# A change to a kernel

A Trainium2 kernel in raw Bass. Each change is traced through the code before it is run; then its result is given, and at the end why.

## The inputs

From the reference program:

~~~python
D_MODEL = 1024
BATCH = 1
SEQ = 256
DEPTH = 2
A_HEADS = 8
A_HEAD_DIM = 64
A_WIDTH = A_HEADS * A_HEAD_DIM
DILATED_PATTERNS = ((128, 1), (512, 4), (2048, 16))
A_HALF_STEPS = 64
A_BLOCK = 64
REL_BUCKETS = 32
REL_MAX_DISTANCE = 1024
B_HEADS = 4
B_KEY_DIM = 128
B_VAL_DIM = 256
B_K_WIDTH = B_HEADS * B_KEY_DIM
B_V_WIDTH = B_HEADS * B_VAL_DIM
B_GATE_RANK = 16
B_GATE_NORMALIZER = 16.0
C_HEADS = 12
C_HEAD_DIM = 128
C_WIDTH = C_HEADS * C_HEAD_DIM
MIX_WIDTH = A_WIDTH + B_V_WIDTH
AB_IN_WIDTH = 3 * A_WIDTH + 2 * B_K_WIDTH + B_V_WIDTH + 2 * B_GATE_RANK + MIX_WIDTH
C_IN_WIDTH = 5 * C_WIDTH
CHUNK = 32
N_EVEN = (DEPTH + 1) // 2
N_ODD = DEPTH // 2
NORM_EPS = 1e-5
DEEPNORM_ALPHA = (2 * DEPTH) ** 0.25
DEEPNORM_BETA = (8 * DEPTH) ** -0.25
DN_HEADS = 8
DN_DK = 64
DN_DV = 64
DN_CHUNK = 64
CONV_W = 4
DN_QKV = DN_HEADS * (2 * DN_DK + DN_DV)
NSA_HEADS = 8
NSA_GROUPS = 2
NSA_HPG = NSA_HEADS // NSA_GROUPS
NSA_DH = 64
CMP_LEN = 32
CMP_STRIDE = 16
SEL_LEN = 64
def setup_inputs(seed=0):
    out = dict(first_inputs(seed))
    for name, value in second_inputs(seed + 1).items():
        if name != "x":
            out[name + "_2"] = value
    return out
def setup_inputs(seed=0):
    import zlib
    import numpy as np
    out = dict(_drawn_inputs(seed))
    spreads = {}
    factors = {'gla_gate_up': 2.699,
     'gla_gate_bias': 4.956,
     'gla_norm': 7.85,
     'hgrn_lower_bounds': 8.0,
     'hgrn_norm': 8.0,
     'rel_bias': 8.0,
     'b_ada_2': 3.366,
     'norm_mix_2': 2.7,
     'dn_norm_2': 6.5,
     'cmp_pos_2': 7.676,
     'q_norm_2': 8.0,
     'k_norm_2': 8.0,
     'norm_ffn_2': 4.588}
    for name, (base, spread) in spreads.items():
        noise = np.random.default_rng([zlib.crc32(name.encode()), seed]).standard_normal(out[name].shape)
        drawn = base * np.exp(spread * noise) if base else spread * noise
        out[name] = jnp.asarray(drawn.astype(out[name].dtype))
    for name, factor in factors.items():
        out[name] = (out[name] * factor).astype(out[name].dtype)
    return out
~~~

## The kernel

This version passes the check below. Parts that the changes do not touch are left out, as marked.

~~~python
from contextlib import ExitStack
import numpy as np
import concourse.bass as bass
from concourse import mybir
F32 = mybir.dt.float32
I32 = mybir.dt.int32
U8 = mybir.dt.uint8
U32 = mybir.dt.uint32
ALU = mybir.AluOpType
ACT = mybir.ActivationFunctionType
AX = mybir.AxisListType
P = 128
S = 256
NT = S // P
D = 1024
KC = D // P
DEPTH = 2
A_HEADS, A_DIM = 8, 64
# ... lines 19 to 31 left out
DIST = 2 * S
# ... lines 33 to 41 left out
FFN = 3584
N_EXP = 8
GROUPS = FFN // 512
SLOTS = 7
MIX_SLOTS = 4
SLOT = 4096
# ... lines 48 to 55 left out
C_BEFORE, C_ONE, C_SLOT = C_BLK + P, C_BLK + 2 * P, C_BLK + 3 * P
# ... lines 57 to 102 left out
def network(nc, I, const_f, const_m, const_hot, const_times, out, upto=9):
    ctx = ExitStack()
    with ctx:
        def sb(name, shape, dt=F32):
            return ctx.enter_context(nc.sbuf_tensor(name, shape, dt))
        sems = {}
        def sem(name):
            if name not in sems:
                sems[name] = ctx.enter_context(nc.semaphore(name))
            return sems[name]
        X = sb("X", [P, NT, D])
        HT = sb("HT", [P, KC, S])
        RING = sb("RING", [P, SLOTS * SLOT])
        PROJ = sb("PROJ", [P, 5120])
        MODB = sb("MODB", [P, 3 * D])
# ... lines 118 to 124 stand in the diff
        router_w = sb("router_w", [P, KC, N_EXP])
        PSA = ctx.enter_context(nc.psum_tensor("PSA", [P, 2, 1024], F32))
        PSB = ctx.enter_context(nc.psum_tensor("PSB", [P, 4, 512], F32))
        SCR = RING[:, MIX_SLOTS * SLOT:SLOTS * SLOT]
# ... lines 129 to 131 left out
        squares = SCR[:, 11776:12032]
        lr_w = SCR[:, 12032:12288].rearrange("p (k n) -> p k n", k=KC)
        bias_dram = nc.dram_tensor("bias_by_distance", [A_HEADS, DIST], F32, kind="Internal")
        ident = CF[:, C_ID:C_ID + P]
# ... lines 136 to 142 stand in the diff
        gate_bias = keep(8)
        lower = keep(24).rearrange("p (l h) -> p l h", l=2)
        lb = keep(12)
        omlb = keep(12)
        items = []
        def item(src, slot=None):
            n = len(items)
            mixer = [i for i in items if i[1] < MIX_SLOTS]
            if slot is None:
                slot = (mixer[-1][1] + 1) % MIX_SLOTS if mixer else 0
# ... lines 153 to 155 left out
        def columns(w, c0, n, slot=None):
            return item(w[:, c0:c0 + n].rearrange("(k p) n -> p k n", p=P), slot)
        def rows(w, r0, slot=None):
            return item(w[r0:r0 + 512, :].rearrange("(k p) n -> p k n", p=P), slot)
        def view(n):
            src, slot, _, _ = items[n]
            p, a, b = src.shape
            return RING[0:p, slot * SLOT:slot * SLOT + a * b].rearrange("p (a b) -> p a b", a=a)
# ... lines 164 to 170 left out
        L2 = []
        for l in range(DEPTH):
            w_in, ada = I["w_in_2"][l], I["w_ada_2"][l]
            L2.append(dict(
# ... lines 175 to 179 left out
                cmp=item(I["w_cmp1_2"][l].rearrange("k (l d) e -> d (k l) e", d=NSA_D)),
                mg=[columns(w_in, 3368 + 512 * j, 512) for j in range(4)],
                oa=rows(I["w_oa_2"][l], 0),
                ob=rows(I["w_ob_2"][l], 0),
                out=[rows(I["w_out_2"][l], 512 * j) for j in range(2)],
                ada_f=[columns(ada, 512 * j, 512) for j in range(6, 12)],
# ... lines 186 to 196 stand in the diff
            return len(row_list) - 1
        R_GLA = row(I["gla_norm"][0:1, :])
        R_LN = [[row(I["ln_gain"][0:1, :]), row(I["ln_bias"][0:1, :])]]
        R_HGRN = [row(I["hgrn_norm"][0:1, 512 * g:512 * g + 512]) for g in range(3)]
        R_LN.append([row(I["ln_gain"][1:2, :]), row(I["ln_bias"][1:2, :])])
# ... lines 202 to 212 left out
        def phase(eng, name):
            k = phases.setdefault(eng, 0) + 1
            phases[eng] = k
            eng.drain().then_inc(sem("phase"), 1)
            eng.wait_ge(sem("phase"), 3 * k)
        def wait_item(pe, n):
            pe.wait_ge(sem(f"slot_loaded{items[n][1]}"), 16 * (items[n][3] + 1))
# ... lines 220 to 224 left out
        def project_tokens(pe, n, cols=512):
# ... lines 226 to 229 left out
            W = view(n)
# ... lines 231 to 234 left out
            mm.then_inc(sem("item_used"), 1)
        def project_features(pe, n):
# ... lines 237 to 240 left out
            W = view(n)
# ... lines 242 to 245 left out
            mm.then_inc(sem("item_used"), 1)
        def take(act, n, dst, func=ACT.Copy, scale=1.0, cols=512, tokens=True):
            k = pair_of("act")
            act.wait_ge(sem("item_used"), n + 1)
            src = PSA[:, k % 2, :].rearrange("p (a b) -> p a b", a=2 if tokens else 4)[:, :, 0:cols]
            act.activation(dst, src, func, scale=scale).then_inc(sem("pair_taken"), 1)
        def skip_pairs(eng, n):
            pairs[eng] = pairs.get(eng, 0) + n
        turns = {}
        def pe_turn(pe, src, n_chunks, name):
            for g in range(n_chunks // 2):
# ... lines 257 to 264 left out
                mm.then_inc(sem("turned"), 1)
        def take_turned(eng, dst, n_chunks):
            for g in range(n_chunks // 2):
                k = turns.setdefault("take", 0)
                turns["take"] = k + 1
                eng.wait_ge(sem("turned"), k + 1)
# ... lines 271 to 443 left out
        def update(c, V):
            at = 512 * (c % 2) + V * (c // 4)
# ... lines 446 to 514 left out
        def pe_out(pe, its, YT):
            for n, it in enumerate(its):
                wait_item(pe, it)
                W = view(it)
# ... lines 519 to 524 left out
                mm.then_inc(sem("item_used"), 1)
        def dve_layer_norm(dve, its, layer):
            dve.wait_ge(sem("item_used"), its[-1] + 1)
# ... lines 528 to 630 left out
        def act_first(act):
            act.dma_start(CF[:, :], const_f).then_inc(sem("tables"), 16)
            act.dma_start(PROJ[:, 0:M_BYTES], const_m).then_inc(sem("masks_loaded"), 16)
            for dst, src in ((hot_sb, const_hot), (rel_sb[:, :], I["rel_bias"]), (times_sb, const_times)):
                act.dma_start(dst, src).then_inc(sem("bias_tables"), 16)
# ... lines 636 to 647 left out
            act.activation(lrT[:, :, :], PSB[0:16, 0:2, 0:S], ACT.Copy).then_inc(sem("lr_taken"), 1)
# ... lines 649 to 664 left out
        def dve_first(dve):
# ... lines 666 to 678 left out
            for t in range(NT):
                for par in range(2):
                    rs = att_rs[:, t * A_HEADS + par:(t + 1) * A_HEADS:2]
                    dst = Y3[:, t, 0:512].rearrange("p (h o e) -> p h o e", o=2, e=64)[:, :, par, :]
# ... lines 683 to 712 left out
        def pool_first(pool):
            for n, src in enumerate(row_list):
                if n >= 2:
                    pool.wait_ge(sem("row_used"), n - 1)
                pool.dma_start(row_at(n), src.broadcast_to([P, src.shape[1]])).then_inc(sem(f"row_loaded{n % 2}"), 16)
# ... lines 718 to 720 left out
        def pe_second(pe):
            pe_turn(pe, X, KC, "x")
            pe.wait_ge(sem("turned_taken"), KC + MC // 2)
# ... lines 724 to 733 left out
            pe.wait_ge(sem("turned_taken"), KC + MC)
# ... lines 735 to 796 left out
        def need(eng, name):
            k = asked.get((eng, name), 0) + 1
            asked[eng, name] = k
            eng.wait_ge(sem(name), k)
# ... lines 801 to 825 left out
        sums2 = [keep(16) for _ in range(2)]
        cw = keep(16)
        logits = keep(16).rearrange("p (t e) -> p t e", t=NT)
        top8 = keep(16).rearrange("p (t e) -> p t e", t=NT)
        top_i = keep(16).rearrange("p (t e) -> p t e", t=NT)
# ... lines 831 to 839 stand in the diff
        state_sb = sb("state_sb", [P, 4, DN_D])
        CB = HT[:, :, 0:P]
        H2 = PROJ[:, 0:2 * D].rearrange("p (t f) -> p t f", t=NT)
# ... lines 843 to 885 left out
        YM2 = SCR[:, 5120:7168].rearrange("p (t f) -> p t f", t=NT)
        YMT = SCR[:, 7168:9216].rearrange("p (c t) -> p c t", c=8)
        ACC = PROJ[:, 2 * D:4 * D].rearrange("p (t f) -> p t f", t=NT)
# ... lines 889 to 899 stand in the diff
            for n in its:
                wait_item(dve, n)
                W = view(n)
                dve.tensor_scalar(W[:, 0, :], W[:, 0, :], cT[:, 0:1], None, ALU.mult)
# ... lines 904 to 907 left out
        def pe_ada(pe, its):
            need(pe, "c_spread")
            for m in range(3):
# ... lines 911 to 913 left out
                for hf in range(2):
                    n = its[2 * m + hf]
                    wait_item(pe, n)
                    W = view(n)
# ... lines 918 to 921 left out
                    pe.matmul(PSA[:, k % 2, 512 * hf:512 * hf + 512], ONES, W[:, 0, :], start=False, stop=True)\
                        .then_inc(sem("item_used"), 1)
            need(pe, "h_ready")
            pe_turn(pe, H2, KC, "h")
            pe.wait_ge(sem("turned_taken"), turns["pe"])
        def act_ada(act, its):
# ... lines 928 to 932 left out
            for m in range(3):
                k = pair_of("act")
                act.wait_ge(sem("item_used"), its[2 * m + 1] + 1)
                act.activation(MODB[:, D * m:D * m + D], PSA[:, k % 2, :], ACT.Copy).then_inc(sem("pair_taken"), 1)
        def dve_ada(dve, its, rws):
            dve.memset(ONES, 1.0)
            dve.tensor_copy(CB, cT.unsqueeze(2).broadcast_to([P, KC, P])).then_inc(sem("c_spread"), 1)
# ... lines 940 to 958 left out
            dve.tensor_tensor(H2, H2, m0.unsqueeze(1).broadcast_to([P, NT, D]), ALU.add).then_inc(sem("h_ready"), 1)
# ... lines 960 to 964 left out
        def dve_positions(dve):
            dve.tensor_copy(pos_f, pos_i.bitcast(I32))
            dve.drain()
            ang, turn = SCR[:, 4096:4192].rearrange("p (g f) -> p g f", g=3), SCR[:, 4192:4384].rearrange("p (k g f) -> p k g f", k=2, g=3)
# ... lines 969 to 973 left out
            for k in range(2):
# ... lines 975 to 978 left out
                src = ang
                for part in two_pi:
                    dve.scalar_tensor_tensor(trig[k], turn[:, k], -part, src, ALU.mult, ALU.add)
                    dve.drain()
                    src = trig[k]
# ... lines 984 to 996 left out
        def pe_delta(pe, l):
            L = L2[l]
# ... lines 999 to 1008 left out
            for t in range(NT):
                for g in range(3):
# ... lines 1011 to 1015 left out
                    mm.then_inc(sem("turned"), 1)
# ... lines 1017 to 1093 left out
        def act_delta(act, l):
            L = L2[l]
# ... lines 1096 to 1163 left out
                    dve.wait_ge(sem("turned"), k + 1)
# ... lines 1165 to 1272 left out
        def pe_nsa(pe, l):
            L = L2[l]
# ... lines 1275 to 1287 left out
            W = view(L["cmp"])
# ... lines 1289 to 1297 left out
            mm.then_inc(sem("item_used"), 1)
            need(pe, "cmp_hidden")
            w2 = cmp_prm[:, l, 64:192].rearrange("p (k e) -> p k e", k=2)
# ... lines 1301 to 1348 left out
        def act_nsa(act, l):
            L = L2[l]
# ... lines 1351 to 1358 left out
            act.wait_ge(sem("item_used"), L["cmp"] + 1)
# ... lines 1360 to 1372 left out
            act.activation(KCT, PSB[:, 0, 0:30], ACT.Copy).then_inc(sem("kc_taken"), 1)
# ... lines 1374 to 1377 left out
            act.activation(PCT.rearrange("p t g q -> p (t g q)"), PSB[:, 2, :], ACT.Copy).then_inc(sem("cmp_ptaken"), 1)
# ... lines 1379 to 1382 left out
        def dve_nsa(dve, l):
# ... lines 1384 to 1453 left out
            dve.tensor_tensor(s3, s3, cmp_m.unsqueeze(2).broadcast_to([P, 16, 15]), ALU.subtract).then_inc(sem("cmp_scored"), 1)
# ... lines 1455 to 1465 left out
            gate = nsa_gate.rearrange("p t h k -> p (t h) k")
# ... lines 1467 to 1487 left out
        def pe_join(pe, l):
            L = L2[l]
            pe_turn(pe, OB, 4, "ob")
            for n, src in ((L["oa"], OAT), (L["ob"], OBT)):
                if src is OBT:
                    pe.wait_ge(sem("turned_taken"), turns["pe"])
# ... lines 1494 to 1497 left out
            pe.wait_ge(sem("turned_taken"), turns["pe"])
# ... lines 1499 to 1502 left out
        def dve_join(dve, l):
            L = L2[l]
            take_turned(dve, OBT, 4)
            ps = PSA[:, :, :]
            dve.wait_ge(sem("item_used"), L["oa"] + 1)
# ... lines 1508 to 1510 left out
            dve.wait_ge(sem("item_used"), L["ob"] + 1)
# ... lines 1512 to 1517 left out
            dve.wait_ge(sem("item_used"), L["out"][1] + 1)
# ... lines 1519 to 1541 left out
        def dve_router(dve):
# ... lines 1543 to 1553 left out
            place = CF[:, C_EXP:C_EXP + N_EXP]
            dve.drain()
            for t in range(NT):
                dve.tensor_scalar(chosen1, place, top8[:, t, 0:1], None, ALU.is_equal)
                dve.drain()
                dve.scalar_tensor_tensor(chosen[:, t, :], place, top8[:, t, 1:2], chosen1, ALU.is_equal, ALU.add)
                dve.drain()
            dve.drain().then_inc(sem("chosen"), 1)
            need(dve, "top_exp")
            dve.tensor_scalar(top_w[:, :, 0], top_w[:, :, 1], 1.0, None, ALU.add)
            dve.drain()
# ... lines 1565 to 1722 stand in the diff
            dve.drain()
            dve.tensor_tensor(X[:, :, :], X[:, :, :], ACC, ALU.add)
            phase(dve, "ffn done")
        PAIRS_BEFORE = 10 + 15
        def pe_block2(pe):
            for l in range(DEPTH):
                pe_ada(pe, L2[l]["ada"])
                pe_delta(pe, l)
                pe_nsa(pe, l)
                pe_join(pe, l)
# ... lines 1733 to 1751 stand in the diff
                act_ada(act, L2[l]["ada"])
                act_delta(act, l)
                act_nsa(act, l)
                act_join(act, l)
# ... lines 1756 to 1770 stand in the diff
            for l in range(DEPTH):
                dve_ada(dve, L2[l]["ada"][l:], R_MIX[l])
                dve_delta(dve, l)
                dve_nsa(dve, l)
                dve_join(dve, l)
# ... lines 1776 to 1794 stand in the diff
                  (up_w[:, :, :], I["gla_gate_up"][0].rearrange("d r n -> r d n"))]
        for d in range(2):
            consts.append((gate_bias[:, 4 * d:4 * d + 4], I["gla_gate_bias"][0, d].rearrange("(h p) -> p h", p=P)))
            consts.append((lower[:, d, :], I["hgrn_lower_bounds"][d].rearrange("(h p) -> p h", p=P)))
        N_CONST = len(consts)
        later = [(cT, I["c_2"][0].rearrange("(k p) -> p k", p=P)),
# ... lines 1801 to 1819 left out
        def _(sp):
            sp.dma_start(X[:, :, :], I["x"][0].rearrange("(t p) f -> p t f", p=P)).then_inc(sem("x_loaded"), 16)
            free = 0
# ... lines 1823 to 1850 stand in the diff
        @block.gpsimd
        def _(pool):
            for dst, src in consts:
                pool.dma_start(dst, src, allow_slow_non_contiguous=True).then_inc(sem("consts"), 16)
# ... lines 1855 to 1857 left out
            src = bass.AP(tensor=bias_dram, offset=1, ap=[[1, P], [DIST, A_HEADS], [1, 3 * P]])
            pool.dma_start(bias_t, src).then_inc(sem("bias_spread"), 16)
            pool.memset(pos_i.bitcast(I32), 0)
            pool.drain()
            for dst, src in later:
                pool.dma_start(dst, src, allow_slow_non_contiguous=True).then_inc(sem("later"), 16)
            pool_first(pool)
        @block.scalar
        def _(act):
# ... lines 1867 to 1870 left out
        def _(dve):
# ... lines 1872 to 1876 left out
        def _(pe):
# ... lines 1878 to 1893 left out
~~~

## The check

Each version is built for the chip and then run in the instruction-level simulator with its race detector on. The run must end, and the outputs must be finite and agree with the reference within bounds. A version can fail by a data race, a semaphore race, a deadlock, NaN or inf, wrong values, a read of memory that it has not written, or a refusal by the build. The simulator fills memory that was never written with NaN and refuses most reads of bytes that still belong to an earlier tile.

## Change 1, to the kernel above

~~~diff
--- before.py
+++ after.py
@@ -118,7 +118,7 @@
         ROW = sb("ROW", [P, 2 * D])
         CF = sb("CF", [P, C_FLOATS])
         CM = sb("CM", [P, M_BYTES], U8)
-        small = sb("small", [P, 1664])
+        small = sb("small", [P, 1792])
         norm_rows = sb("norm_rows", [P, DEPTH, 5, 64])
         cmp_prm = sb("cmp_prm", [NSA_D, DEPTH, 192])
         ab_w = sb("ab_w", [P, 2, KC, 16])
@@ -136,7 +136,7 @@
         at = [0]
         def keep(n):
             at[0] += n
-            assert at[0] <= 1664
+            assert at[0] <= 1792
             return small[:, at[0] - n:at[0]]
         stat = keep(64)
         stats6 = keep(24)
@@ -186,11 +186,20 @@
             ))
             if l == 0:
                 w1, w3, w2 = I["w1_dense_2"][0], I["w3_dense_2"][0], I["w2_dense_2"][0]
-            else:
-                w1, w3, w2 = I["w1_moe_2"][0, 0], I["w3_moe_2"][0, 0], I["w2_moe_2"][0, 0]
-            L2[l]["ffn"] = [(columns(w1, 512 * g, 512, (3 * g) % SLOTS), columns(w3, 512 * g, 512, (3 * g + 1) % SLOTS),
-                             rows(w2, 512 * g, (3 * g + 2) % SLOTS)) for g in range(GROUPS)]
-        PER_EXPERT = 3 * GROUPS
+                L2[l]["ffn"] = [(columns(w1, 512 * g, 512, (3 * g) % SLOTS), columns(w3, 512 * g, 512, (3 * g + 1) % SLOTS),
+                                 rows(w2, 512 * g, (3 * g + 2) % SLOTS)) for g in range(GROUPS)]
+        PAIRS_OF_EXPERTS = N_EXP // 2
+        CAP = (P, P // 2)
+        turn_items = []
+        for g in range(GROUPS):
+            for which in range(2):
+                turn_items += [(which, "gate", g), (which, "up", g)] + ([(which, "down", g - 1)] if g else [])
+        turn_items += [(which, "down", GROUPS - 1) for which in range(2)]
+        PER_TURN = len(turn_items)
+        turn_at = {what: j for j, what in enumerate(turn_items)}
+        STATIC = len(items)
+        slot_loads = [sum(1 for i in items if i[1] == slot) for slot in range(SLOTS)]
+        assert PER_TURN % SLOTS == 0
         row_list = []
         def row(src):
             row_list.append(src)
@@ -831,9 +840,14 @@
         top_w = keep(4).rearrange("p (t e) -> p t e", t=NT)
         chosen = keep(2 * N_EXP).rearrange("p (t e) -> p t e", t=NT)
         chosen1 = keep(N_EXP)
-        TURN_COLS = 2 * N_EXP + 1
-        t_weight = keep(NT * TURN_COLS).rearrange("p (t n) -> p t n", t=NT)
-        t_place = keep(NT * TURN_COLS).rearrange("p (t n) -> p t n", t=NT)
+        TURN_COLS = N_EXP + 1
+        t_weight = [keep(NT * TURN_COLS).rearrange("p (t n) -> p t n", t=NT) for _ in range(2)]
+        t_place = [keep(NT * TURN_COLS).rearrange("p (t n) -> p t n", t=NT) for _ in range(2)]
+        e_place = keep(NT * N_EXP).rearrange("p (t e) -> p t e", t=NT)
+        e_weight = keep(NT * N_EXP).rearrange("p (t e) -> p t e", t=NT)
+        by_rank = keep(2 * NT * N_EXP).rearrange("p (k t e) -> p k t e", k=2, t=NT)
+        rank_key, rank_sorted, rank_i, rank_f = keep(8), keep(8), keep(8), keep(8)
+        turns_l = keep(1)
         turns_f = keep(1)
         turns_i = keep(1)
         rms_x = keep(2)
@@ -889,11 +903,17 @@
         SILU = [PROJ[:, 4096 + S * b:4096 + S * b + S] for b in range(2)]
         HID = [PROJ[:, 4608 + S * b:4608 + S * b + S] for b in range(2)]
         EX = Y3.ap().rearrange("p t f -> p (t f)")
-        HTG = EX[:, 0:1024].rearrange("p (k s) -> p k s", k=KC)
-        YG = EX[:, 1024:2048]
-        SELT = EX[:, 2048:2304].rearrange("p (t q) -> p t q", t=NT)
-        SEL = EX[:, 2304:2560].rearrange("p (t q) -> p t q", t=NT)
-        SELW = EX[:, 2560:2816].rearrange("p (t q) -> p t q", t=NT)
+        FREE = HT.ap().rearrange("p k t -> p (k t)")
+        HTG = [EX[:, 0:1024].rearrange("p (k s) -> p k s", k=KC), EX[:, 1024:1536].rearrange("p (k s) -> p k s", k=KC)]
+        ACTED = [ROW[:, 0:512], ROW[:, 512:768]]
+        HIDT = [ROW[:, 1024:1536].rearrange("p (q s) -> p q s", q=4),
+                ROW[:, 1536:1792].rearrange("p (a b s) -> p a b s", a=2, b=2)]
+        YG = [MODB[:, 0:1024], MODB[:, 1024:1536]]
+        SEL = [FREE[:, 256 * k:256 * k + 256].rearrange("p (t q) -> p t q", t=NT) for k in range(2)]
+        SELW = [FREE[:, 512 + 256 * k:768 + 256 * k].rearrange("p (t q) -> p t q", t=NT) for k in range(2)]
+        SELT = FREE[:, 1024:1536].rearrange("p (k t q) -> p k t q", k=2, t=NT)
+        PERMUTE = FREE[:, 1536:1600].rearrange("p (r e) -> p r e", r=N_EXP)
+        PERMUTED = FREE[:, 1600:1664].rearrange("p (r e) -> p r e", r=N_EXP)
         ADA_SUMMED = 5
         ONES = HT[:, 0, P:2 * P]
         def dve_ada_sums(dve, its):
@@ -1565,158 +1585,283 @@
             dve.reciprocal(top_w[:, :, 0], top_w[:, :, 0])
             dve.drain()
             dve.tensor_tensor(top_w[:, :, 1], top_w[:, :, 1], top_w[:, :, 0], ALU.mult)
-            dve.memset(t_weight, 0.0)
-            dve.memset(t_place, -1e9)
-            dve.drain()
-            for t in range(NT):
-                w = t_weight[:, t, 0:N_EXP]
+            for k in range(2):
+                dve.memset(t_weight[k], 0.0)
+                dve.memset(t_place[k], -1e9)
+            dve.drain()
+            for t in range(NT):
+                w = e_weight[:, t, :]
                 dve.tensor_scalar(w, place, top8[:, t, 0:1], top_w[:, t, 0:1], ALU.is_equal, ALU.mult)
                 dve.tensor_scalar(chosen1, place, top8[:, t, 1:2], top_w[:, t, 1:2], ALU.is_equal, ALU.mult)
                 dve.drain()
                 dve.tensor_tensor(w, w, chosen1, ALU.add)
                 dve.drain()
             need(dve, "places")
-            dve.tensor_reduce(turns_f, PSB[:, 1, 16:24], AX.X, ALU.max)
-            for t in range(NT):
-                c1 = t_place[:, t, 0:N_EXP]
-                dve.scalar_tensor_tensor(c1, PSB[:, 1, 8 * t:8 * t + 8], 1e6, chosen[:, t, :], ALU.add, ALU.mult)
-                dve.drain()
-                dve.tensor_scalar(c1, c1, -1e6, None, ALU.add)
+            dve.scalar_tensor_tensor(rank_key, PSB[:, 1, 16:24], float(N_EXP), place, ALU.mult, ALU.subtract)
+            for t in range(NT):
+                dve.scalar_tensor_tensor(e_place[:, t, :], PSB[:, 1, 8 * t:8 * t + 8], 1e6, chosen[:, t, :], ALU.add, ALU.mult)
             dve.drain().then_inc(sem("places_taken"), 1)
-            dve.tensor_copy(t_weight[:, :, N_EXP:2 * N_EXP], t_weight[:, :, 0:N_EXP])
-            dve.tensor_scalar(t_place[:, :, N_EXP:2 * N_EXP], t_place[:, :, 0:N_EXP], float(-P), None, ALU.add)
-            dve.tensor_scalar(turns_f, turns_f, P + 0.5, float(N_EXP), ALU.is_gt, ALU.mult)
-            dve.drain()
-            dve.tensor_scalar(turns_f, turns_f, float(N_EXP), None, ALU.add)
+            dve.max(rank_sorted, rank_key)
+            dve.tensor_scalar(e_place, e_place, -1e6, None, ALU.add)
+            dve.drain()
+            dve.max_index(rank_i.bitcast(U32), rank_sorted, rank_key)
+            dve.tensor_scalar(turns_f, rank_sorted[:, 0:1], N_EXP * CAP[0] + 0.5, float(PAIRS_OF_EXPERTS), ALU.is_gt, ALU.mult)
+            dve.tensor_scalar(turns_l, rank_sorted[:, 4:5], N_EXP * CAP[1] + 0.5, float(PAIRS_OF_EXPERTS), ALU.is_gt, ALU.mult)
+            dve.drain()
+            dve.tensor_tensor(turns_f, turns_f, turns_l, ALU.max)
+            dve.tensor_copy(rank_f, rank_i.bitcast(U32))
+            dve.drain()
+            dve.tensor_scalar(turns_f, turns_f, float(PAIRS_OF_EXPERTS), None, ALU.add)
+            dve.tensor_tensor(PERMUTE, place.unsqueeze(1).broadcast_to([P, N_EXP, N_EXP]),
+                              rank_f.unsqueeze(2).broadcast_to([P, N_EXP, N_EXP]), ALU.is_equal)
             dve.drain()
             dve.tensor_copy(turns_i.bitcast(I32), turns_f)
+            dve.drain().then_inc(sem("turns"), 1)
+            for k, src in enumerate((e_place, e_weight)):
+                for t in range(NT):
+                    dve.tensor_tensor(PERMUTED, PERMUTE, src[:, t, :].unsqueeze(1).broadcast_to([P, N_EXP, N_EXP]), ALU.mult)
+                    dve.drain()
+                    dve.tensor_reduce(by_rank[:, k, t, :], PERMUTED, AX.X, ALU.add)
+                    dve.drain()
+            for which in range(2):
+                ranks = slice(0, 4) if which == 0 else slice(7, 3, -1)
+                dve.tensor_copy(t_place[which][:, :, 0:4], by_rank[:, 0, :, ranks])
+                dve.tensor_scalar(t_place[which][:, :, 4:8], by_rank[:, 0, :, ranks], float(-CAP[which]), None, ALU.add)
+                for half_ in range(2):
+                    dve.tensor_copy(t_weight[which][:, :, 4 * half_:4 * half_ + 4], by_rank[:, 1, :, ranks])
             dve.memset(ACC, 0.0)
-            dve.memset(YG, 0.0)
+            for which in range(2):
+                dve.memset(YG[which], 0.0)
             dve.memset(SELT, 0.0)
+            dve.drain()
             dve_select(dve, SEL, 0, False)
             dve.drain().then_inc(sem("select"), 1)
-            dve.drain().then_inc(sem("turns"), 1)
+            dve.drain().then_inc(sem("moe_rows"), 1)
         def turn_count(eng):
             eng.wait_ge(sem("turns"), 1)
-            return eng.value_load(turns_i[0:1, :].bitcast(I32), min_val=N_EXP, max_val=2 * N_EXP)
+            return eng.value_load(turns_i[0:1, :].bitcast(I32), min_val=PAIRS_OF_EXPERTS, max_val=2 * PAIRS_OF_EXPERTS)
         def dve_select(dve, dst, turn, weighted):
-            for t in range(NT):
-                col = bass.ds(turn, 1)
-                if weighted:
-                    dve.tensor_scalar(dst[:, t, :], CF[:, C_SLOT:C_SLOT + P], t_place[:, t, col], t_weight[:, t, col],
-                                      ALU.is_equal, ALU.mult)
-                else:
-                    dve.tensor_scalar(dst[:, t, :], CF[:, C_SLOT:C_SLOT + P], t_place[:, t, col], None, ALU.is_equal)
-        def pe_gather(pe):
-            for c in range(KC):
+            for which in range(2):
+                copies = 2 if weighted and which else 1
+                slots = CF[:, C_SLOT:C_SLOT + CAP[which]].unsqueeze(1).broadcast_to([P, copies, CAP[which]])
                 for t in range(NT):
-                    mm = pe.matmul(PSA[:, 1, P * c:P * c + P], H2[:, t, P * c:P * c + P], SEL[:, t, :],
+                    col = bass.ds(turn, 1)
+                    to = dst[which][:, t, 0:copies * CAP[which]].rearrange("p (a q) -> p a q", a=copies)
+                    if weighted:
+                        dve.tensor_scalar(to, slots, t_place[which][:, t, col], t_weight[which][:, t, col],
+                                          ALU.is_equal, ALU.mult)
+                    else:
+                        dve.tensor_scalar(to, slots, t_place[which][:, t, col], None, ALU.is_equal)
+        def gather_piece(pe, piece):
+            which = piece == 2
+            cap = CAP[which]
+            n = 512 // cap
+            for i in range(n):
+                c = (0 if which else n * piece) + i
+                for t in range(NT):
+                    mm = pe.matmul(PSB[:, MISC, cap * i:cap * i + cap], H2[:, t, P * c:P * c + P], SEL[which][:, t, 0:cap],
                                    start=(t == 0), stop=(t == NT - 1))
-            mm.then_inc(sem("gathered"), 1)
-        def pe_scatter(pe, t, name):
-            for hf in range(2):
-                mm = pe.matmul(PSA[:, 1, 512 * hf:512 * hf + 512], SELT[:, t, :], YG[:, 512 * hf:512 * hf + 512],
-                               start=True, stop=True)
-            mm.then_inc(sem(name), 1)
-        def dve_add(dve, t):
-            return dve.tensor_tensor(ACC[:, t, :], ACC[:, t, :], PSA[:, 1, :], ALU.add)
+            return mm
+        def scatter_piece(pe, piece, bank):
+            t, hf = piece // 2, piece % 2
+            pe.matmul(PSB[:, bank, :], SELT[:, 0, t, :], YG[0][:, 512 * hf:512 * hf + 512], start=True, stop=False)
+            return pe.matmul(PSB[:, bank, :], SELT[64 * hf:64 * hf + 64, 1, t, :], YG[1][64 * hf:64 * hf + 64, :],
+                             start=False, stop=True)
+        def dve_add(dve, piece, bank):
+            t, hf = piece // 2, piece % 2
+            to = ACC[:, t, 512 * hf:512 * hf + 512]
+            return dve.tensor_tensor(to, to, PSB[:, bank, :], ALU.add)
+        def act_gathered(act, piece):
+            which = piece == 2
+            to = HTG[which].rearrange("p k s -> p (k s)")
+            to = to if which else to[:, 512 * piece:512 * piece + 512]
+            act.activation(to, PSB[:, MISC, :], ACT.Copy).then_inc(sem("misc_free"), 1)
         CHUNKS = FFN // P
-        def pe_expert(pe, l, e, turn):
-            fs = L2[l]["ffn"]
-            moe = l == 1
-            xT, width = (HTG, P) if moe else (HT[:, :, :], S)
-            def load(n):
-                pe.wait_ge(sem(f"slot_loaded{items[n][1]}"), 16 * (items[n][3] + 1) + 48 * turn)
+        def pe_dense(pe):
+            fs = L2[0]["ffn"]
             def down(k):
                 g, q = k // 4, k % 4
                 if q == 0:
-                    load(fs[g][2])
+                    wait_item(pe, fs[g][2])
                 W = view(fs[g][2])
-                pe.wait_ge(sem("hidden"), e * CHUNKS + k + 1)
-                if k == 0 and moe:
-                    pe.wait_ge(sem("rows_kept"), turn + 1)
-                for n in range(2 if moe else 4):
+                pe.wait_ge(sem("hidden"), k + 1)
+                for n in range(4):
                     t, hf = n // 2, n % 2
                     mm = pe.matmul(PSA[:, t, 512 * hf:512 * hf + 512], HID[k % 2][:, P * t:P * t + P],
                                    W[:, q, 512 * hf:512 * hf + 512], start=(k == 0), stop=(k == CHUNKS - 1))
                     if q == 2 and n < 2:
                         mm.then_inc(sem("item_used"), 1)
-                    if q == 3 and n == (1 if moe else 3):
+                    if q == 3 and n == 3:
                         mm.then_inc(sem("item_used"), 1)
-            if moe:
-                pe.wait_ge(sem("tokens_taken"), turn + 1)
             for k in range(CHUNKS):
                 g, q = k // 4, k % 4
                 for which, name, free in ((0, "ffn_gate", "ffn_silu"), (1, "ffn_up", "hidden")):
                     if q == 0:
-                        load(fs[g][which])
+                        wait_item(pe, fs[g][which])
                     W = view(fs[g][which])
-                    if moe or k >= 2:
-                        pe.wait_ge(sem(free), e * CHUNKS + k - 1)
+                    if k >= 2:
+                        pe.wait_ge(sem(free), k - 1)
                     for c in range(KC):
-                        mm = pe.matmul(PSB[:, 2 * which + k % 2, 0:width], W[:, c, P * q:P * q + P], xT[:, c, :],
+                        mm = pe.matmul(PSB[:, 2 * which + k % 2, 0:S], W[:, c, P * q:P * q + P], HT[:, c, :],
                                        start=(c == 0), stop=(c == KC - 1))
                     mm.then_inc(sem(name), 1)
                 if k >= 1:
                     down(k - 1)
-                if moe and k == 3:
-                    pe_scatter(pe, 0, "scattered")
-                if moe and k == 6:
-                    pe.wait_ge(sem("added"), 2 * turn + 1)
-                    pe_scatter(pe, 1, "scattered")
-                if moe and k == 11:
-                    pe.wait_ge(sem("added"), 2 * turn + 2)
+            down(CHUNKS - 1)
+        def act_dense(act):
+            for k in range(CHUNKS):
+                act.wait_ge(sem("ffn_gate"), k + 1)
+                if k >= 2:
+                    act.wait_ge(sem("hidden"), k - 1)
+                act.activation(SILU[k % 2], PSB[:, k % 2, 0:S], ACT.Silu).then_inc(sem("ffn_silu"), 1)
+        def dve_dense(dve):
+            for k in range(CHUNKS):
+                dve.wait_ge(sem("ffn_silu"), k + 1)
+                dve.wait_ge(sem("ffn_up"), k + 1)
+                dve.tensor_tensor(HID[k % 2], SILU[k % 2], PSB[:, 2 + k % 2, 0:S], ALU.mult).then_inc(sem("hidden"), 1)
+            dve.wait_ge(sem("item_used"), L2[0]["ffn"][-1][2] + 1)
+            for t in range(NT):
+                dve.tensor_copy(ACC[:, t, :], PSA[:, t, :])
+            dve.drain()
+        GATE, UP, BOTH, MISC = PSB[:, 0, :], PSB[:, 1, :], PSB[:, 2, :], 3
+        OUT = [PSA[:, 0, :], PSA[:, 1, 0:512]]
+        TURNED = PSA[:, 1, 512:1024]
+        MISC_PER_TURN, GATHERS = 8, 3
+        def slot_view(j):
+            slot = j % SLOTS
+            a = 4 if turn_items[j][1] == "down" else KC
+            return RING[:, slot * SLOT:slot * SLOT + SLOT].rearrange("p (a b) -> p a b", a=a)
+        def each(turn, g):
+            return GROUPS * turn + (g + 1)
+        def pieces(turn, k):
+            return MISC_PER_TURN * turn + (GATHERS + k)
+        def used(turn, what):
+            return PER_TURN * turn + (STATIC + turn_at[what] + 1)
+        def pe_moe_turn(pe, turn):
+            def load(what):
+                j = turn_at[what]
+                pe.wait_ge(sem(f"slot_loaded{j % SLOTS}"),
+                           16 * (PER_TURN // SLOTS) * turn + 16 * (slot_loads[j % SLOTS] + j // SLOTS + 1))
+                return slot_view(j)
+            def first(which, kind, g):
+                W = load((which, kind, g))
+                up = kind == "up"
+                if g == 0 and not up:
+                    pe.wait_ge(sem("misc_free"), pieces(turn, which - 1))
+                for c in range(KC):
+                    if which == 0:
+                        mm = pe.matmul(UP if up else GATE, HTG[0][:, c, :], W[:, c, :], start=(c == 0), stop=(c == KC - 1))
+                    else:
+                        for j in range(2):
+                            mm = pe.matmul(BOTH[64 * j:64 * j + 64, 256 * up:256 * up + 256], HTG[1][:, c, :],
+                                           W[:, c, 256 * j:256 * j + 256], start=(c == 0), stop=(c == KC - 1))
+                mm.then_inc(sem("item_used"), 1)
+            def turned(which, g):
+                pe.wait_ge(sem(f"moe_hidden{which}"), each(turn, g))
+                for q in range(2 if which else 4):
+                    mm = pe.transpose(TURNED[:, P * q:P * q + P], ACTED[which][:, P * q:P * q + P], ident)
+                mm.then_inc(sem(f"moe_turned{which}"), 1)
+            def down(which, g):
+                W = load((which, "down", g))
+                pe.wait_ge(sem(f"moe_turned_taken{which}"), each(turn, g))
+                for q in range(4):
+                    for hf in range(2):
+                        cols = W[:, q, 512 * hf:512 * hf + 512]
+                        start, stop = g == 0 and q == 0, g == GROUPS - 1 and q == 3
+                        if which == 0:
+                            mm = pe.matmul(OUT[0][:, 512 * hf:512 * hf + 512], HIDT[0][:, q, :], cols, start=start, stop=stop)
+                        else:
+                            mm = pe.matmul(OUT[1][64 * hf:64 * hf + 64, :], HIDT[1][:, q % 2, q // 2, :], cols, start=start, stop=stop)
+                mm.then_inc(sem("item_used"), 1)
+            def misc(k):
+                pe.wait_ge(sem("misc_free"), pieces(turn, k))
+                if k == 0:
+                    pe.wait_ge(sem("moe_rows"), turn + 1)
+                if k == 4:
                     pe.wait_ge(sem("select_w"), turn + 1)
-                    for t in range(NT):
-                        mm = pe.transpose(PSA[:, 1, P * t:P * t + P], SELW[:, t, :], ident)
-                    mm.then_inc(sem("select_turned"), 1)
-                if moe and k == 15:
-                    pe.wait_ge(sem("select_t"), turn + 1)
+                if k == 5:
                     pe.wait_ge(sem("select"), turn + 2)
-                    pe_gather(pe)
-            down(CHUNKS - 1)
-        def act_expert(act, l, e, turn):
-            moe = l == 1
-            width = P if moe else S
-            for k in range(CHUNKS):
-                act.wait_ge(sem("ffn_gate"), e * CHUNKS + k + 1)
-                if moe or k >= 2:
-                    act.wait_ge(sem("hidden"), e * CHUNKS + k - 1)
-                act.activation(SILU[k % 2][:, 0:width], PSB[:, k % 2, 0:width], ACT.Silu).then_inc(sem("ffn_silu"), 1)
-                if moe and k == 12:
-                    act.wait_ge(sem("select_turned"), turn + 1)
-                    act.activation(SELT.rearrange("p t q -> p (t q)"), PSA[:, 1, 0:S], ACT.Copy).then_inc(sem("select_t"), 1)
-            if moe:
-                act.wait_ge(sem("gathered"), turn + 2)
-                act.wait_ge(sem("ffn_up"), (e + 1) * CHUNKS)
-                act_tokens(act)
-                act.wait_ge(sem("item_used"), turn * PER_EXPERT + (L2[1]["ffn"][-1][2] + 1))
-                act.activation(YG, PSA[:, 0, :], ACT.Copy).then_inc(sem("rows_kept"), 1)
-        def act_tokens(act):
-            act.activation(HTG.rearrange("p k s -> p (k s)"), PSA[:, 1, :], ACT.Copy).then_inc(sem("tokens_taken"), 1)
-        def dve_expert(dve, l, e, turn):
-            moe = l == 1
-            width = P if moe else S
-            for k in range(CHUNKS):
-                dve.wait_ge(sem("ffn_silu"), e * CHUNKS + k + 1)
-                dve.wait_ge(sem("ffn_up"), e * CHUNKS + k + 1)
-                dve.tensor_tensor(HID[k % 2][:, 0:width], SILU[k % 2][:, 0:width], PSB[:, 2 + k % 2, 0:width], ALU.mult)\
-                    .then_inc(sem("hidden"), 1)
-                if moe and k in (4, 7):
-                    t = (k - 4) // 3
-                    dve.wait_ge(sem("scattered"), 2 * turn + 1 + t)
-                    dve_add(dve, t).then_inc(sem("added"), 1)
-                if moe and k == 9:
+                if k < 4:
+                    mm = scatter_piece(pe, k, MISC)
+                elif k == 4:
+                    for which in range(2):
+                        for t in range(NT):
+                            mm = pe.transpose(PSB[:, MISC, 256 * which + P * t:256 * which + P * t + P], SELW[which][:, t, :], ident)
+                else:
+                    mm = gather_piece(pe, k - 5)
+                mm.then_inc(sem("misc"), 1)
+            for g in range(GROUPS):
+                first(0, "gate", g)
+                if g < 4:
+                    misc(g)
+                first(0, "up", g)
+                if g:
+                    down(0, g - 1)
+                    turned(1, g - 1)
+                if g == 4:
+                    misc(4)
+                first(1, "gate", g)
+                first(1, "up", g)
+                if g:
+                    down(1, g - 1)
+                turned(0, g)
+            misc(5)
+            down(0, GROUPS - 1)
+            misc(6)
+            turned(1, GROUPS - 1)
+            misc(7)
+            down(1, GROUPS - 1)
+        def act_moe_turn(act, turn):
+            def silu(which, g):
+                act.wait_ge(sem("item_used"), used(turn, (which, "up" if which else "gate", g)))
+                n = 256 if which else 512
+                act.activation(ACTED[which], (BOTH if which else GATE)[:, 0:n], ACT.Silu).then_inc(sem(f"moe_silu{which}"), 1)
+            def take_hidden(which, g):
+                act.wait_ge(sem(f"moe_turned{which}"), each(turn, g))
+                if which:
+                    to, src = HIDT[1].rearrange("p a b s -> p (a b s)"), TURNED[:, 0:256]
+                else:
+                    to, src = HIDT[0].rearrange("p q s -> p (q s)"), TURNED
+                act.activation(to, src, ACT.Copy).then_inc(sem(f"moe_turned_taken{which}"), 1)
+            def take_misc(k):
+                act.wait_ge(sem("misc"), pieces(turn, k + 1))
+                if k == 4:
+                    act.activation(SELT.rearrange("p k t q -> p (k t q)"), PSB[:, MISC, :], ACT.Copy).then_inc(sem("misc_free"), 1)
+                else:
+                    act_gathered(act, k - 5)
+            for g in range(GROUPS):
+                silu(0, g)
+                if g:
+                    take_hidden(1, g - 1)
+                if g == 4:
+                    take_misc(4)
+                silu(1, g)
+                take_hidden(0, g)
+            take_misc(5)
+            take_misc(6)
+            take_hidden(1, GROUPS - 1)
+            take_misc(7)
+            act.wait_ge(sem("item_used"), used(turn, (1, "down", GROUPS - 1)))
+            act.activation(YG[0], OUT[0], ACT.Copy)
+            act.activation(YG[1], OUT[1], ACT.Copy).then_inc(sem("moe_rows"), 1)
+        def dve_moe_turn(dve, turn):
+            def hidden(which, g):
+                dve.wait_ge(sem(f"moe_silu{which}"), each(turn, g))
+                dve.wait_ge(sem("item_used"), used(turn, (which, "up", g)))
+                up = BOTH[:, 256:512] if which else UP
+                dve.tensor_tensor(ACTED[which], ACTED[which], up, ALU.mult).then_inc(sem(f"moe_hidden{which}"), 1)
+            for g in range(GROUPS):
+                if g < 4:
+                    dve.wait_ge(sem("misc"), pieces(turn, g + 1))
+                    dve_add(dve, g, MISC).then_inc(sem("misc_free"), 1)
+                hidden(0, g)
+                if g == 0:
                     dve_select(dve, SELW, turn, True)
                     dve.drain().then_inc(sem("select_w"), 1)
-                if moe and k == 13:
+                if g == 1:
                     dve_select(dve, SEL, turn + 1, False)
                     dve.drain().then_inc(sem("select"), 1)
-            if not moe:
-                dve.wait_ge(sem("item_used"), L2[0]["ffn"][-1][2] + 1)
-                for t in range(NT):
-                    dve.tensor_copy(ACC[:, t, :], PSA[:, t, :])
-                dve.drain()
+                hidden(1, g)
         def dve_ffn_end(dve):
             for t in range(NT):
                 dve.tensor_tensor(ACC[:, t, :], ACC[:, t, :], MODB[:, 2 * D:3 * D], ALU.mult)
@@ -1733,19 +1878,21 @@
                 pe_ada(pe, L2[l]["ada_f"])
                 if l == 0:
                     phase(pe, "ffn")
-                    pe_expert(pe, 0, 0, 0)
+                    pe_dense(pe)
                 else:
                     pe_router(pe)
                     phase(pe, "ffn")
+                    need(pe, "select")
+                    for piece in range(GATHERS):
+                        if piece:
+                            pe.wait_ge(sem("misc_free"), piece)
+                        gather_piece(pe, piece).then_inc(sem("misc"), 1)
                     n_turns = turn_count(pe)
-                    need(pe, "select")
-                    pe_gather(pe)
                     with pe.Fori(0, n_turns) as turn:
-                        pe_expert(pe, 1, turn + 1, turn)
+                        pe_moe_turn(pe, turn)
                     phase(pe, "experts done")
-                    pe_scatter(pe, 0, "last_rows")
-                    need(pe, "last_added")
-                    pe_scatter(pe, 1, "last_rows")
+                    for piece in range(4):
+                        scatter_piece(pe, piece, piece).then_inc(sem("last_rows"), 1)
                 phase(pe, "ffn done")
         def act_block2(act):
             for l in range(DEPTH):
@@ -1756,15 +1903,16 @@
                 act_ada(act, L2[l]["ada_f"])
                 if l == 0:
                     phase(act, "ffn")
-                    act_expert(act, 0, 0, 0)
+                    act_dense(act)
                 else:
                     act_router(act)
                     phase(act, "ffn")
+                    for piece in range(GATHERS):
+                        act.wait_ge(sem("misc"), piece + 1)
+                        act_gathered(act, piece)
                     n_turns = turn_count(act)
-                    act.wait_ge(sem("gathered"), 1)
-                    act_tokens(act)
                     with act.Fori(0, n_turns) as turn:
-                        act_expert(act, 1, turn + 1, turn)
+                        act_moe_turn(act, turn)
                     phase(act, "experts done")
                 phase(act, "ffn done")
         def dve_block2(dve):
@@ -1776,19 +1924,18 @@
                 dve_ada(dve, L2[l]["ada_f"][2:], R_FFN[l])
                 if l == 0:
                     phase(dve, "ffn")
-                    dve_expert(dve, 0, 0, 0)
+                    dve_dense(dve)
                     dve_ada_sums(dve, L2[l + 1]["ada"][0:1])
                 else:
                     dve_router(dve)
                     phase(dve, "ffn")
-                    dve.drain().then_inc(sem("rows_kept"), 1)
                     n_turns = turn_count(dve)
                     with dve.Fori(0, n_turns) as turn:
-                        dve_expert(dve, 1, turn + 1, turn)
+                        dve_moe_turn(dve, turn)
                     phase(dve, "experts done")
-                    for t in range(NT):
+                    for piece in range(4):
                         need(dve, "last_rows")
-                        dve_add(dve, t).then_inc(sem("last_added"), 1)
+                        dve_add(dve, piece, piece)
                     dve.drain()
                 dve_ffn_end(dve)
         consts = [(lr_w[:, :, :], w_ab[:, 3584:3616].rearrange("(k p) n -> p k n", p=P)),
@@ -1823,28 +1970,33 @@
             for n, (src, slot, before, _) in enumerate(items):
                 if before is not None:
                     sp.wait_ge(sem("item_used"), before + 1)
-                for l in range(DEPTH):
-                    if n == L2[l]["ffn"][0][0]:
-                        free = l + 1
+                if n == L2[0]["ffn"][0][0]:
+                    free = 1
                 if slot >= MIX_SLOTS:
                     sp.wait_ge(sem("scratch_free"), free)
                 sp.dma_start(view(n), src).then_inc(sem(f"slot_loaded{slot}"), 16)
-            first = L2[1]["ffn"][0][0]
-            moe = [I[name][0] for name in ("w1_moe_2", "w3_moe_2", "w2_moe_2")]
+            moe = {kind: I[name][0] for kind, name in (("gate", "w1_moe_2"), ("up", "w3_moe_2"), ("down", "w2_moe_2"))}
             n_turns = turn_count(sp)
-            expert_reg = sp.alloc_register("expert")
-            with sp.Fori(1, n_turns) as turn:
-                sp.reg_mov(expert_reg, turn & (N_EXP - 1))
-                e = sp.snap(expert_reg, min_val=0, max_val=N_EXP - 1)
-                for j in range(PER_EXPERT):
-                    g, which = j // 3, j % 3
-                    w = moe[which][bass.ds(e, 1)]
-                    if which < 2:
+            ranked = [sp.alloc_register(f"ranked{r}") for r in range(N_EXP)]
+            for r in range(N_EXP):
+                sp.reg_mov(ranked[r], sp.value_load(rank_i[0:1, r:r + 1].bitcast(I32), min_val=0, max_val=N_EXP - 1))
+            spare = sp.alloc_register("spare")
+            with sp.Fori(0, n_turns) as turn:
+                e = [sp.snap(ranked[r], min_val=0, max_val=N_EXP - 1) for r in (0, N_EXP - 1)]
+                for j, (which, kind, g) in enumerate(turn_items):
+                    w = moe[kind][bass.ds(e[which], 1)]
+                    if kind == "down":
+                        src = w[:, 512 * g:512 * g + 512, :].rearrange("a (k p) n -> p (a k) n", p=P)
+                    else:
                         src = w[:, :, 512 * g:512 * g + 512].rearrange("a (k p) n -> p (a k) n", p=P)
-                    else:
-                        src = w[:, 512 * g:512 * g + 512, :].rearrange("a (k p) n -> p (a k) n", p=P)
-                    sp.wait_ge(sem("item_used"), turn * PER_EXPERT + (first + j - SLOTS + 1))
-                    sp.dma_start(view(first + j), src).then_inc(sem(f"slot_loaded{j % SLOTS}"), 16)
+                    sp.wait_ge(sem("item_used"), turn * PER_TURN + (STATIC + j - SLOTS + 1))
+                    sp.dma_start(slot_view(j), src).then_inc(sem(f"slot_loaded{j % SLOTS}"), 16)
+                for order in (range(4), range(7, 3, -1)):
+                    order = list(order)
+                    sp.reg_mov(spare, ranked[order[0]])
+                    for a, b in zip(order, order[1:]):
+                        sp.reg_mov(ranked[a], ranked[b])
+                    sp.reg_mov(ranked[order[-1]], spare)
             sp.wait_ge(sem("result"), 1)
             sp.dma_start(out[0].rearrange("(t p) f -> p t f", p=P), X[:, :, :]).then_inc(sem("out_stored"), 16)
             sp.wait_ge(sem("out_stored"), 16)
~~~

### Trace

1. Hunks in order.
- `small` 1664 → 1792 floats; the assert in `keep` follows.
- Items: expert weights leave `items`; new `turn_items`, `PER_TURN`, `STATIC`, `slot_loads`, `CAP = (128, 64)`.
- `keep`: two `t_weight`/`t_place`, `e_place`, `e_weight`, `by_rank`, `rank_*`, `turns_l`.
- Views: `HTG` in Y3; `ACTED`, `HIDT` in ROW; `YG` in MODB; `SEL`, `SELW`, `SELT`, `PERMUTE(D)` in HT.
- Router tail, select, gather/scatter in PSB bank 3, dense split off, `*_moe_turn` with GATE, UP, BOTH = PSB banks 0, 1, 2, OUT and TURNED in PSA; semaphores `misc`, `misc_free`, `moe_*`.
- Block loops of PE, ACT, DVE: prologue gathers, final scatter into banks 0–3.
- SP: ranked registers, 42 loads per turn.

2. Space. `keep`: 34+34 floats become 36+36, plus 16+16+32+32+1; net +101 against +128 of room. The SBUF total cannot be formed.

3. Ring. `PER_TURN` = 4 + 6·6 + 2 = 42, divisible by 7. PE order per g: gate0, up0, down0(g−1), gate1, up1, down1(g−1), equal to `turn_items`; each adds one `item_used`. SP waits `STATIC + j - SLOTS + 1`: the item seven back, same slot. Turn 0, j<7 counts the last seven static items (`out` 2, `ada_f` 6, or earlier), and `turns` is raised after `pe_router`, which follows `pe_ada`. `load` for j=0, turn 0: 16·(slot_loads[0]+1); turn 1: +96, six loads per slot. Consistent. Whether scratch (slots 4–6) is dead at `turns` depends on left-out lines.

4. `misc`/`misc_free`. Prologue: pieces 0–2 raise both to 3. `misc(k)` waits `8·turn+3+k`: k=0 needs 3 in turn 0, 11 in turn 1 (3 + 4 DVE adds + 4 ACT takes). Each `misc` increment follows the previous free, so the DVE and ACT increments alternate strictly. `first(0,"gate",0)` waits `pieces(turn,-1)` = 2 (pieces 0, 1 fill HTG[0]); `first(1,…)` waits 3. Bank 3 has one user at a time.

5. Overwrites of HTG, SEL, SELW, SELT. `misc(5)` is issued after `first(1,"up",6)`; matmuls complete in program order, so the ACT copy into HTG follows its last readers. `SEL` is rewritten at g=1 after DVE waited on `misc` for pieces later than the gathers. `SELW` is rewritten at g=0 of the next turn, after `misc` passed piece 4. `SELT` is copied after scatters 0–3. Closed.

6. TURNED (PSA bank 3), shared by both experts. `turned(1,g-1)` comes after `down(0,g-1)`, which waited `moe_turned_taken0`; `turned(0,g)` after `down(1,g-1)`, which waited `moe_turned_taken1`. At the tail `turned(1,6)` follows `down(0,6)`. OUT[0] is banks 0–1, OUT[1] bank 2; TURNED shares with neither.

7. GATE, UP, BOTH. Can `first(0,"gate",g+1)` overwrite GATE under the Silu? It follows `turned(0,g)`, which waits `moe_hidden0`, implying both `silu(0,g)` and the UP read are done. BOTH for g+1 is written after `turned(1,g)`, which waits `moe_hidden1`. `silu(1,g)` waits for "up", so ACT does not read bank 2 while PE writes it; DVE reads it only after `moe_silu1`. Closed.

8. ACTED and HIDT. `silu(0,g+1)` waits for gate0(g+1), issued after `turned(0,g)` read ACTED[0]. `silu(1,g+1)` likewise follows `turned(1,g)`. `take_hidden(0,g)` waits `moe_turned0`, issued after `down(0,g-1)` read HIDT[0]; `take_hidden(1,g)` after `down(1,g-1)`. Across turns, `turned(0,0)` follows `down(·,6)` on PE.

9. Written-bits in BOTH. The Trainium skill (PSUM — Partial Sum Buffer) states that a first matmul clears the bits of its bank only on the quadrants it writes. j=0 writes partitions 0–63, j=1 64–127, so the interleaved groups are independent. The "up" start clears bits after the gate group is finished, data kept. OUT[1] splits by `hf` into the same halves. Gather groups in bank 3 run one after the other.

10. Layout of expert 1. BOTH partition 64j+s holds ffn columns 256j…; transposing `ACTED[1][:, 128q:]` puts (j, slot) in columns, so HIDT[1] is `[p, a=q, b=j, s]`. Down chunk q = 2j+a reads `[:, q % 2, q // 2, :]`. Matches. OUT[1] partitions 64hf+s hold half hf; `SELW[1]` has two copies, so `SELT[64hf:,1,t]` gives slots on those partitions.

11. `scatter_piece`. First matmul: 128 rows, `start=True`. Second: 64 rows from partition 64·hf, both operands starting together, same bank. The same page warns that two writes from different row tiles of one tiling mode into one bank collide. The first is the full array and the second a 64-row tile whose rows it also occupies, so they are not two row tiles of one mode. Consecutive 64-row matmuls never meet: inside turns a `misc_free` wait lies between pieces, at the end each piece has its own bank. How the pair of a full and a half tile is judged, the Trainium skill does not say; this stays a risk.

12. YG and OUT. `misc(0)` waits `moe_rows` ≥ turn+1: 1 from the router (memsets drained), then ACT's second copy. The first copy carries no increment, but ScalarE's queue is strict FIFO per the page of step 9. `down(0,0)` with `start` follows `misc(0)`, so OUT is free. ACT rewrites YG after `down(1,6)`, long after the scatters. YG covers MODB[0:1536], shift and scale, last read before `h_ready`; `dve_ffn_end` reads 2048:3072, untouched.

13. HT and ROW reuse. DVE writes PERMUTE, SEL and SELT after `need(dve, "places")`, which PE can raise only after the logits that read HT. The body of `pe_router` is left out. The last row read is in `dve_ada`, before phase "ffn"; the `row_list` tail is left out.

14. Ranks. `rank_key` = 8·count − place, distinct if `place` holds distinct values. For counts above 128 the key is at least 1032 − place, above 1024.5 for place ≤ 7. `C_EXP` is left out. Rank 4 holds at most 512/5 = 102 ≤ 128 tokens, so two passes of 64 suffice. SP rotates 0→1→2→3 and 7→6→5→4, equal to columns 0–3 and 4–7; `turn + 1` reaches column 8, the −1e9 fill. Each dependent DVE pair has a drain between: `max`→`max_index`→`rank_f`→PERMUTE→PERMUTED→`by_rank`→`t_place`→select. `rank_i` is drained before `turns`.

15. Initialised reads. `SELW[0]` uses 128 columns per t, `SELW[1]` 2·64: fully written. `SEL[1]` is written and read on 0:64. SELT and YG are zeroed before the first scatter. Bank 3 is fully written for every take.

16. End. After phase "experts done", PE writes banks 0–3, DVE reads bank p after `last_rows` p+1 while PE works in later banks. The four adds touch disjoint ACC parts.

17. Build. `ranks = slice(7, 3, -1)` is a negative step on a DVE read; steps of −1 are allowed for the engine. SP holds nine more registers plus snaps; the limit is not given.

18. No certain fault was found. The riskiest new access is the second matmul of `scatter_piece` into the bank just written; next are TURNED, closed by `pe.wait_ge(sem(f"moe_turned_taken{which}"), …)`, and SP's register use. The forecast is a pass, with moderate confidence given the size of the change.

Verdict before the run: it passes the check (chance of passing: 60 in 100).

### Result

The version passed the check. It also gave the right result on a Trainium2 chip.

## Why change 1 passed

A near version failed with a data race:

~~~text
PsumBankConflict: PSUM bank conflict (core 0): Activation READ(PSB) and the earlier PE WRITE(PSB) both use PSUM bank 6, partitions 0-31, and nothing orders them: the earlier instruction is PE instruction #4597 and engine Activation is only synchronized with PE instructions through #4588.
Prior Instruction I-11131 :  PE Matmult out=[dt.float32@PSB_set+1280:[[2048, 64], [1, 256]]] in=[dt.float32@RING_set+14336:[[28672, 128], [1, 256]], dt.float32@Y3_set+1280:[[3072, 128], [1, 64]]] start_tensor_calc=False stop_tensor_calc=False tile_size=(128, 64) tile_position=(0, 0) 
[cut]
~~~

From that version to this one:

~~~diff
--- before.py
+++ after.py
@@ -1814,5 +1814,5 @@
         def act_moe_turn(act, turn):
             def silu(which, g):
-                act.wait_ge(sem("item_used"), used(turn, (which, "gate", g)))
+                act.wait_ge(sem("item_used"), used(turn, (which, "up" if which else "gate", g)))
                 n = 256 if which else 512
                 act.activation(ACTED[which], (BOTH if which else GATE)[:, 0:n], ACT.Silu).then_inc(sem(f"moe_silu{which}"), 1)
~~~

The easiest place to break was `BOTH`, which is `PSB[:, 2, :]`: for `which == 1` the gate goes to columns 0:256 and the up product to 256:512 of the same bank. PE issues `first(1, "up", g)` straight after `first(1, "gate", g)`, with only the weight load to wait for. The Trainium skill (PSUM — Partial Sum Buffer) gives the rule: two engines on one bank and quadrant at once collide, even on disjoint columns.

The line that keeps it right is in `silu`: `act.wait_ge(sem("item_used"), used(turn, (which, "up" if which else "gate", g)))`. ScalarE reads the bank only after PE has finished the up matmuls. For `which == 0`, `GATE` and `UP` are separate banks, so "gate" suffices.

The near version waited for "gate" in both cases. Its message names an Activation read and a PE write in bank 6, likely `BOTH`, after the four banks of PSA. I-11131 writes 64 partitions by 256 columns at `PSB_set+1280` = 2·512 + 256, the up half. Its `Y3_set+1280` operand, 64 wide, lies in `HTG[1]`. Activation was synchronized only through #4588, not #4597; the message does not name the read, likely the Silu.

The trace in hindsight. The forecast was right. Step 7 decided it: "`silu(1,g)` waits for "up", so ACT does not read bank 2 while PE writes it". The last step did not rank that access among the riskiest; it named `scatter_piece`, TURNED and SP's registers.

Two details are false, and neither changes the verdict. In step 4 the DVE and ACT increments do not alternate: `misc` and `misc_free` alternate, and within a turn DVE frees bank 3 four times, then ACT four times. In step 17 SP gains eight registers, not nine: nine are added and `expert_reg` is removed.

Steps 2, 3, 13, 14 and 17 rested on left-out lines or unknown limits. The pass and the correct chip run settle them for these inputs: space, scratch slots, HT and ROW reuse, `place`, the reversed slice and the registers. Step 11's full-tile and half-tile pair in one bank raised no conflict and gave the right result on the chip. Whether the second round of turns was taken is not shown.

To carry over. When a change packs two matmul outputs into one PSUM bank on the same partitions, check that the reader of the first waits for the last PE write into that bank, not only for the write of its own columns, or that PE waits for that reader before it writes the second.
